# A change to a kernel

A Trainium2 kernel in Tile. Each change is traced through the code before it is run; then its result is given, and at the end why.

## The inputs

From the reference program:

~~~python
D_MODEL = 1024
BATCH = 1
SEQ = 512
DEPTH = 2
N_A = DEPTH // 2
N_B = DEPTH - N_A
POOL_WINDOWS = (2, 4, 8, 16)
N_POOL_GROUPS = len(POOL_WINDOWS)
GROUP_CH = D_MODEL // N_POOL_GROUPS
HEAD_DIM = 64
N_Q_HEADS = D_MODEL // HEAD_DIM
N_KV_HEADS = 4
Q_PER_KV = N_Q_HEADS // N_KV_HEADS
WINDOW = 128
BLOCK = 128
ROPE_THETA = 10000.0
ATTN_SCALE = 1.0 / math.sqrt(HEAD_DIM)
NEG_INF = -1e30
D_FF = 2816
CONV_WIDTH = 3
RMS_EPS = 1e-6
kernel_name = "yoco_pool_swa_sink_hybrid"
_drawn_inputs = setup_inputs
def setup_inputs(seed: int = 0) -> dict:
    key = jax.random.key(seed)
    ks = jax.random.split(key, 20)
    f32 = jnp.float32
    D, F = D_MODEL, D_FF
    HQD, HKVD = N_Q_HEADS * HEAD_DIM, N_KV_HEADS * HEAD_DIM
    def gain(k, shape):
        return 1.0 + 0.05 * jax.random.normal(k, shape, f32)
    x = jax.random.normal(ks[0], (BATCH, SEQ, D), f32)
    positions = jnp.broadcast_to(jnp.arange(SEQ, dtype=jnp.int32)[None, :], (BATCH, SEQ))
    return {
        "x": x,
        "positions": positions,
        "mix_pre_g": gain(ks[1], (DEPTH, D)),
        "mix_post_g": gain(ks[2], (DEPTH, D)),
        "pool_w": jax.random.normal(ks[3], (N_A, N_POOL_GROUPS, GROUP_CH, GROUP_CH), f32) * GROUP_CH ** -0.5,
        "pool_scale": 1.0 + 0.1 * jax.random.normal(ks[4], (N_A, D), f32),
        "kv_norm_g": gain(ks[5], (D,)),
        "w_kv": jax.random.normal(ks[6], (D, 2 * HKVD), f32) * D ** -0.5,
        "w_q": jax.random.normal(ks[7], (N_B, D, HQD), f32) * D ** -0.5,
        "w_o": jax.random.normal(ks[8], (N_B, HQD, D), f32) * HQD ** -0.5,
        "sinks": jax.random.normal(ks[9], (N_B, N_Q_HEADS), f32),
        "ffn_pre_g": gain(ks[10], (DEPTH, D)),
        "ffn_post_g": gain(ks[11], (DEPTH, D)),
        "ffn_w_in": jax.random.normal(ks[12], (DEPTH, D, 2 * F), f32) * D ** -0.5,
        "ffn_conv_w": jax.random.normal(ks[13], (DEPTH, CONV_WIDTH, 2 * F), f32) * CONV_WIDTH ** -0.5,
        "ffn_conv_b": 0.01 * jax.random.normal(ks[14], (DEPTH, 2 * F), f32),
        "ffn_w_out": jax.random.normal(ks[15], (DEPTH, F, D), f32) * F ** -0.5,
    }
def setup_inputs(seed=0):
    import zlib
    import numpy as np
    out = dict(_drawn_inputs(seed))
    spreads = {}
    factors = {'sinks': 2.681, 'ffn_conv_b': 3.54}
    for name, (base, spread) in spreads.items():
        noise = np.random.default_rng([zlib.crc32(name.encode()), seed]).standard_normal(out[name].shape)
        drawn = base * np.exp(spread * noise) if base else spread * noise
        out[name] = __import__('jax').numpy.asarray(drawn.astype(out[name].dtype))
    for name, factor in factors.items():
        out[name] = (out[name] * factor).astype(out[name].dtype)
    return out
~~~

## The kernel

This version passes the check below. Parts that the changes do not touch are left out, as marked.

~~~python
import math
from contextlib import ExitStack
import numpy as np
import concourse.bass as bass
import concourse.tile as tile
from concourse import mybir
F32 = mybir.dt.float32
F32R = mybir.dt.float32r
I32 = mybir.dt.int32
AF = mybir.ActivationFunctionType
ALU = mybir.AluOpType
PSUM = bass.MemoryType.PSUM
P = 128
S = 512
D = 1024
NB = S // P
KC = D // P
FF = 2816
NF = FF // P
NH = 16
NKV = 4
HD = 64
WINDOWS = (2, 4, 8, 16)
EPS = 1e-6
SCALE = 1.0 / math.sqrt(HD)
NEG = -1e30
THETA = 10000.0
NP = NF // 2
U_POOL = 0
U_IN = (1, 55)
U_D1 = (23, 77)
U_D2 = (34, 88)
U_K, U_V, U_Q, U_O = 45, 46, 47, 51
N_UNITS = 99
N_SLOTS = 3
W_OUT = (23, 66)
W_SHIFT = -11
C_ID = 0
C_GAIN = 128
C_LATE = C_GAIN + 24
C_MASK = C_LATE
C_FREQ = C_MASK + 256
C_CONV = C_FREQ + 32
C_END = C_CONV + 2 * 44 * 4
EDGE = max(WINDOWS)
TWO_PI = 2.0 * math.pi
MAGIC = 12582912.0
def _pieces(v, bits, n):
    out = []
    for _ in range(n - 1):
        q = 2.0 ** (math.floor(math.log2(v)) + 1 - bits)
        c = math.floor(v / q) * q
        out.append(c)
        v -= c
    out.append(float(np.float32(v)))
    return out
def build(nc, tc, ctx, a, out):
    ctx_mix = ExitStack()
    pw = ctx.enter_context(tc.tile_pool(name="pw", bufs=N_SLOTS))
    pc = ctx.enter_context(tc.tile_pool(name="pc", bufs=1))
    ps = ctx.enter_context(tc.tile_pool(name="ps", bufs=8, space=PSUM))
    pd = ctx.enter_context(tc.tile_pool(name="pd", bufs=1, space=bass.MemoryType.DRAM))
    def bank(name):
        return ps.tile([P, 512], F32, tag="ps", name=name)
    warm = pc.tile([P, P], F32, tag="t4", name="warm", bufs=3)
    nc.vector.memset(warm, 1.0)
    row = pc.tile([P, D], F32, tag="bc", name="row", bufs=2)
    nc.vector.memset(row, 0.0)
    nc.sync.dma_start(row[0:1], a["pool_scale"])
    x = [pc.tile([P, D], F32, tag="x", name=f"x{b}", bufs=4) for b in range(NB)]
    def new_xT(name):
        h = pc.tile([P, NB, KC, P], F32R, tag="xTh", name=f"xTh_{name}")
        l = pc.tile([P, NB, KC, P], F32R, tag="xTl", name=f"xTl_{name}")
        return h, l
    xT = new_xT("f0")
    for h in range(2):
        nc.sync.dma_start(x[0][:, h * 512 : (h + 1) * 512], a["x"][0][:, h * 512 : (h + 1) * 512])
    cst = pc.tile([P, C_FREQ], F32, tag="cst", name="cst")
    nc.sync.dma_start(cst[:, :C_LATE], a["cst"][:, :C_LATE])
    ident = cst[:, C_ID : C_ID + P]
    mask = cst[:, C_MASK : C_MASK + 256]
    def gain_col(which, kc):
        o = C_GAIN + which * KC + kc
        return cst[:, o : o + 1]
    convs = {}
    def load_conv(l):
        convs[l] = pc.tile([P, 44 * 4], F32, tag="conv", name=f"conv{l}")
        o = C_CONV + l * 44 * 4
        nc.sync.dma_start(convs[l], a["cst"][:, o : o + 44 * 4])
    def conv_col(l, ch, k):
        o = ch * 4 + k
        return convs[l][:, o : o + 1]
    mhalf = pc.tile([P, 1], F32, tag="mhalf", name="mhalf")
    nc.gpsimd.memset(mhalf, -0.5)
    raws, slots, homes = {}, {}, {}
    sums = [[pd.tile([P, 2048], F32, tag=f"tw{l}_{p}", name=f"tw{l}_{p}") for p in range(NP)] for l in range(2)]
    def source(i):
        for l in range(2):
            if U_D1[l] <= i < U_D1[l] + NP:
                p = i - U_D1[l]
                return [(slice(0, 512), a["ws"][W_OUT[l] + p][:, 0:512]), (slice(512, 2048), sums[l][p][:, 0:1536])]
            if U_D2[l] <= i < U_D2[l] + NP:
                p = i - U_D2[l]
                return [(slice(0, 1024), a["ws"][W_OUT[l] + p][:, 1024:2048]), (slice(1024, 1536), sums[l][p][:, 1536:2048])]
        return [(slice(0, 2048), a["ws"][i if i < U_D1[0] else i + W_SHIFT])]
    def load(i):
        if i in raws or i >= N_UNITS:
            return
        r = pw.tile([P, 2048], F32, tag="raw", name=f"raw{i}", bufs=2)
        for cols, src in source(i):
            nc.sync.dma_start(r[:, cols], src)
        raws[i] = r
    def new_slot(i):
        pool, t = homes.get(i, (pw, ""))
        return tuple(pool.tile([P, 2048], F32R, tag=n + t, name=f"{n}{i}") for n in ("wh", "wl"))
    def scale(i, q):
        load(i)
        o = C_GAIN + (1 if i >= U_Q else 2) * KC + 2 * q
        r3 = raws[i][:, q * 512 : (q + 1) * 512].rearrange("p (k c) -> p k c", k=2)
        nc.gpsimd.tensor_tensor(r3, r3, cst[:, o : o + 2].unsqueeze(2).to_broadcast([P, 2, 256]), ALU.mult)
    deferred = []
    def piece(i, q, low=None, defer=False):
        if q == 0:
            load(i)
            slots[i] = new_slot(i)
        s = slice(q * 512, (q + 1) * 512)
        r, hi, lo = raws[i][:, s], slots[i][0][:, s], slots[i][1][:, s]
        nc.scalar.copy(hi, r)
        def rest():
            (low or nc.vector).tensor_tensor(lo, r, hi.bitcast(F32), ALU.subtract)
            if q == 3:
                for k in (1, 2):
                    load(i + k)
        if defer:
            deferred.append(rest)
        else:
            rest()
    def split(i):
        if i in slots or i >= N_UNITS:
            return
        load(i)
        r = raws[i]
        if U_K <= i < U_O:
            for q in range(4):
                scale(i, q)
            for q in range(4):
                piece(i, q)
            return
        hi, lo = new_slot(i)
        w = 768 if any(u <= i < u + NP for u in U_D2) else 1024
        for h in range(2):
            s = slice(h * w, (h + 1) * w)
            nc.scalar.copy(hi[:, s], r[:, s])
            nc.vector.tensor_tensor(lo[:, s], r[:, s], hi[:, s].bitcast(F32), ALU.subtract)
        slots[i] = (hi, lo)
        for k in (1, 2):
            load(i + k)
    def ahead(i, n=N_SLOTS):
        for k in range(i, i + n):
            split(k)
    def bcast_row(ap, name):
        t = pc.tile([P, D], F32, tag="bc", name=name, bufs=2)
        nc.sync.dma_start(t, ap.partition_broadcast(P))
        return t
    def rstd_of(src, junk, name):
        ss = pc.tile([P, 4], F32, tag="ss", name=f"ss_{name}", bufs=6)
        for h in range(2):
            nc.scalar.activation(junk[:, h * 512 : (h + 1) * 512], src[h], AF.Square, scale=1.0 / math.sqrt(D),
                                 accum_out=ss[:, h : h + 1])
        return rstd_end(ss)
    def rstd_end(ss):
        nc.gpsimd.tensor_scalar(ss[:, 0:1], ss[:, 0:1], EPS, None, ALU.add)
        nc.gpsimd.tensor_tensor(ss[:, 2:3], ss[:, 0:1], ss[:, 1:2], ALU.add)
        nc.gpsimd.tensor_tensor(ss[:, 3:4], ss[:, 2:3], mhalf, ALU.pow)
        return ss[:, 3:4]
    def halves(t):
        return [t[:, h * 512 : (h + 1) * 512] for h in range(2)]
    def post_norm(b, acc, grow, name):
        t = pc.tile([P, D], F32, tag="t4", name=f"pt_{name}{b}", bufs=3)
        r = rstd_of(acc, t, f"p_{name}{b}")
        gs, ts_, xs = halves(grow), halves(t), halves(x[b])
        for h in range(2):
            nc.vector.tensor_tensor(ts_[h], acc[h], gs[h], ALU.mult)
        for h in range(2):
            nc.vector.scalar_tensor_tensor(xs[h], ts_[h], r, xs[h], ALU.mult, ALU.add)
    xna, xnr = {}, {}
    def pre_a(b):
        xna[b] = pc.tile([P, D], F32, tag="t4", name=f"xn_a{b}", bufs=3)
        xnr[b] = rstd_of(halves(x[b]), xna[b], f"n_a{b}")
    def pre_b(b):
        for h in range(2):
            nc.scalar.activation(halves(xna[b])[h], halves(x[b])[h], AF.Identity, scale=xnr[b])
    def pre_norm(b, grow, name):
        xn = pc.tile([P, D], F32, tag="t4", name=f"xn_{name}{b}", bufs=3)
        r = rstd_of(halves(x[b]), xn, f"n_{name}{b}")
        for h in range(2):
            o, i = halves(xn)[h], halves(x[b])[h]
            nc.vector.scalar_tensor_tensor(o, i, r, halves(grow)[h], ALU.mult, ALU.mult)
        return xn
    def transpose_in(b, xn, xT, name):
        for h in range(2):
            pt = bank(f"tr_{name}{b}{h}")
            for k in range(4):
                kc = h * 4 + k
                nc.tensor.transpose(pt[:, k * P : (k + 1) * P], xn[:, kc * P : (kc + 1) * P], ident)
            hi = xT[0][:, b, h * 4 : (h + 1) * 4, :].rearrange("p k t -> p (k t)")
            lo = xT[1][:, b, h * 4 : (h + 1) * 4, :].rearrange("p k t -> p (k t)")
            nc.scalar.copy(hi, pt)
            nc.vector.tensor_tensor(lo, pt, hi.bitcast(F32), ALU.subtract)
    def mm3(acc, ah, al, bh, bl, first, last):
        nc.tensor.matmul(acc, ah, bh, start=first, stop=False)
        nc.tensor.matmul(acc, ah, bl, start=False, stop=False)
        nc.tensor.matmul(acc, al, bh, start=False, stop=last)
    pm = ctx_mix.enter_context(tc.tile_pool(name="mix", bufs=1, reuse_waits="tile"))
    band = pm.tile([P, 4, 2 * P + EDGE], F32, tag="band", name="band")
# ... lines 216 to 221 left out
    post_row = bcast_row(a["mix_post_g"][0], "mpost0")
# ... lines 223 to 229 left out
    def keep_busy(n):
        for _ in range(n):
            nc.tensor.matmul(scratch[:, :P], warm, warm, start=True, stop=True)
    keep_busy(13)
    wp = pm.tile([P, 8, 256], F32, tag="wp", name="wp")
    xns, xnf = {}, {}
    def mix_norm(b):
        xm = pm.tile([P, D], F32, tag="xm", name=f"xm{b}", bufs=NB)
        r = rstd_of(halves(x[b]), xm, f"m{b}")
        for h in range(2):
            nc.vector.tensor_scalar(halves(xm)[h], halves(x[b])[h], r, None, ALU.mult)
        xns[b] = xm
    parts = [pm.tile([P, D], F32R, tag=f"row{i}", name=f"row{i}") for i in range(2)]
    one = pm.tile([P, P], F32R, tag="one", name="one")
    def mix_row():
        nc.vector.tensor_copy(one, warm)
        nc.scalar.copy(parts[0], row)
        nc.vector.tensor_tensor(parts[1], row, parts[0].bitcast(F32), ALU.subtract)
    def mix_weights():
        for h in range(2):
            for i in range(2):
                nc.tensor.matmul(scale_row[h], one, parts[i][:, h * 512 : (h + 1) * 512], start=i == 0, stop=i == 1)
        pr = raws[U_POOL]
        for c in range(8):
            g = c // 2
            nc.vector.scalar_tensor_tensor(wp[:, c, :], pr[:, c * 256 : (c + 1) * 256], gain_col(0, c),
                                           scale_row[g // 2][:, (g % 2) * 256 : (g % 2 + 1) * 256], ALU.mult, ALU.mult)
    def mix_pool(b):
        d = pm.tile([P, D], F32, tag="d", name=f"d{b}", bufs=2)
# ... lines 259 to 272 left out
    def mix_map(b, d):
        acc = [bank(f"my{b}{h}") for h in range(2)]
        for g in range(4):
            o = acc[g // 2][:, (g % 2) * 256 : (g % 2) * 256 + 256]
            for k in range(2):
                c = g * 2 + k
                nc.tensor.matmul(o, d[:, c * P : (c + 1) * P], wp[:, c, :], start=k == 0, stop=k == 1)
        return acc
    def mix_post(b, acc):
        post_norm(b, acc, post_row, "m0")
    def mix_pre(b):
        xnf[b] = pre_norm(b, pre_row, "f0")
    def mix_T(b):
        transpose_in(b, xnf[b], xT, "f0")
    def low(i, q):
        piece(i, q, nc.gpsimd)
# ... lines 289 to 321 left out
    def start0():
        yield 0, (0, 2)
        mix_T(2)
        yield 1, (0, 2), (0,)
        mix_T(3)
        ctx_mix.close()
        yield 1, (0, 2), (1,)
        ahead(U_IN[0])
        rope_tables()
        yield 0, (2, 4)
        yield 1, (2, 4)
    sin_t = pc.tile([P, NB, 32], F32, tag="sin", name="sin_t")
    cos_t = pc.tile([P, NB, 32], F32, tag="cos", name="cos_t")
    def rope_tables():
        small = pc.tile([P, 32 + 2 * NB], F32, tag="t4", name="freq", bufs=3)
# ... lines 337 to 339 left out
        rp = pc.tile([P, 4, NB, 32], F32, tag="t4", name="rope_tmp", bufs=3)
# ... lines 341 to 350 left out
        src = ang
# ... lines 352 to 358 left out
        nc.scalar.activation(sin_t, r, AF.Sin)
        nc.vector.scalar_tensor_tensor(ang, r, -1.0, r, ALU.mult, ALU.max)
        nc.vector.tensor_scalar(ang, ang, -1.0, math.pi / 2, ALU.mult, ALU.add)
        nc.scalar.activation(cos_t, ang, AF.Sin)
    def up(l, xT, j, accs, blks, sides=(0, 1)):
        hi, lo = slots[U_IN[l] + j]
        hi4 = hi.rearrange("p (k s c) -> p k s c", k=KC, s=2)
        lo4 = lo.rearrange("p (k s c) -> p k s c", k=KC, s=2)
        if j not in accs:
            accs[j] = [bank(f"u{l}_{j}_{s}") for s in range(2)]
        b0, b1 = blks
        for s in sides:
            o = accs[j][s][:, b0 * P : b1 * P].rearrange("p (b t) -> p b t", t=P)
            for k in range(KC):
                mm3(o, hi4[:, k, s, :], lo4[:, k, s, :],
                    xT[0][:, b0:b1, k, :], xT[1][:, b0:b1, k, :], k == 0, k == KC - 1)
    def ffn_start(l, xT, parts):
        accs = {}
        for j, *part in parts:
            up(l, xT, j, accs, *part)
        return accs
    def ffn(l, xT, accs, post_row):
        with tc.tile_pool(name=f"ffn{l}", bufs=1, reuse_waits="tile") as pf:
            G2 = pf.tile([P, NP, 3, 256], F32, tag="G2", name=f"G2_{l}")
            with tc.tile_pool(name=f"ffn{l}a", bufs=1, reuse_waits="tile") as p1:
                first(l, xT, accs, p1, G2)
                X, Z = pass1(l, p1, G2)
            with tc.tile_pool(name=f"ffn{l}b", bufs=1, reuse_waits="tile") as p2:
                pass2(l, p2, G2, X, Z, post_row)
    g_parts, G1s = {}, {}
    def first(l, xT, accs, p1, G2):
        G1 = G1s[l] = p1.tile([P, NP * 768 + 256], F32, tag="G1", name=f"G1_{l}")
        def w4(name, dt=F32):
            return p1.tile([P, 1024], dt, tag="w4", name=name, bufs=5)
        def conv(t, u, ch):
            nc.scalar.activation(t, u, AF.Identity, bias=conv_col(l, ch, 3), scale=conv_col(l, ch, 2))
            nc.vector.scalar_tensor_tensor(t[:, 1:], u[:, : S - 1], conv_col(l, ch, 1), t[:, 1:], ALU.mult, ALU.add)
            nc.vector.scalar_tensor_tensor(t[:, 2:], u[:, : S - 2], conv_col(l, ch, 0), t[:, 2:], ALU.mult, ALU.add)
        def act(j):
            p, odd = divmod(j, 2)
            t = w4(f"t_{l}_{j}")
            tg, tv = halves(t)
            conv(tg, accs[j][0], j)
            nc.scalar.activation(tg, tg, AF.Gelu_apprx_tanh)
            conv(tv, accs[j][1], NF + j)
            o = p * 768 + 512
            if odd:
                g, tg, tv = G2[:, p, 0:3:2, :], *(v.rearrange("p (h t) -> p h t", h=2) for v in (tg, tv))
            else:
                g = G1[:, o : o + 512]
            nc.vector.tensor_tensor(g, tg, tv, ALU.mult)
        def g_sums(p):
            o = p * 768
            s2, a11, s1 = (G1[:, o + k * 256 : o + (k + 1) * 256] for k in (1, 2, 3))
            nc.gpsimd.tensor_tensor(s1, s1, G2[:, p, 2, :], ALU.add)
            nc.gpsimd.tensor_tensor(s2, s1, a11, ALU.subtract)
            nc.gpsimd.tensor_tensor(G2[:, p, 1, :], G2[:, p, 0, :], s2, ALU.subtract)
        def w_sums(p):
            q = [w4(f"q{l}_{p}_{i}") for i in range(2)]
            for i in range(2):
                nc.sync.dma_start(q[i], a["ws"][W_OUT[l] + p][:, i * 1024 : (i + 1) * 1024])
            (b11, b12), (b21, b22) = halves(q[0]), halves(q[1])
            nc.gpsimd.tensor_tensor(b22, b22, b12, ALU.subtract)
            nc.gpsimd.tensor_tensor(b12, b12, b11, ALU.subtract)
            nc.gpsimd.tensor_tensor(b11, b11, b22, ALU.add)
            nc.gpsimd.tensor_tensor(b21, b21, b11, ALU.subtract)
            nc.sync.dma_start(sums[l][p][:, 0:1024], q[0])
            nc.sync.dma_start(sums[l][p][:, 1024:1536], b22)
            nc.sync.dma_start(sums[l][p][:, 1536:2048], b21)
        def split1(p):
            o = p * 768
            nc.vector.tensor_tensor(G1[:, o : o + 256], G2[:, p, 2, :], G1[:, o + 256 : o + 512], ALU.subtract)
            h, lo = w4(f"gh_{l}_{p}", F32R), w4(f"gl_{l}_{p}", F32R)
            nc.scalar.copy(h, G1[:, o : o + 1024])
            nc.vector.tensor_tensor(lo, G1[:, o : o + 1024], h.bitcast(F32), ALU.subtract)
            g_parts[l, 1, p] = (h, lo)
        g_parts[l, 1] = split1
        for j in range(NF):
            if j >= len(accs):
                up(l, xT, j, accs, (0, NB))
            if j % 2 == 0:
                w_sums(j // 2)
            if j == NF - 1:
                split1(0)
            act(j)
            if j % 2:
                g_sums(j // 2)
            ahead(U_IN[l] + j)
    def product(l, n, p, gq, wq, accs, is_, start, stop):
        hi, lo = slots[(U_D1, U_D2)[n - 1][l] + p]
        gh, gl = g_parts[l, n, p]
        ws = slice(wq * 512, (wq + 1) * 512)
        for i in is_:
            gs = slice(gq * 256 + i * P, gq * 256 + (i + 1) * P)
            mm3(accs[i], gh[:, gs], gl[:, gs], hi[:, ws], lo[:, ws], start, stop)
    def pass1(l, p1, G2):
        split1 = g_parts[l, 1]
        X = {q: [bank(f"dn{l}_{q}_{i}") for i in range(2)] for q in (1, 6, 5, 7)}
        of = {1: (2, 0), 6: (1, 1), 5: (3, 2), 7: (0, 3)}
        NT = 2
        for p in range(NP - NT):
            split1(p + 1)
            for q in of:
                product(l, 1, p, *of[q], X[q], (0, 1), p == 0, False)
            ahead(U_D1[l] + p)
        split1(NP - 1)
        for q in of:
            for p in range(NP - NT, NP):
                product(l, 1, p, *of[q], X[q], (0, 1), False, p == NP - 1)
        Z12 = pc.tile([P, D], F32, tag="bc", name=f"Z12_{l}", bufs=2)
        zz = pc.tile([P, 4 * D], F32, tag="xTh", name=f"Z_{l}")
        Z = {"12": halves(Z12), "21": halves(zz[:, 0:D]), "22": halves(zz[:, D : 2 * D]),
             "11": halves(zz[:, 2 * D : 3 * D]), "junk": halves(zz[:, 3 * D :])}
        return X, Z
    def pass2(l, p2, G2, X, Z, post_row):
        order = (2, 3, 0, 1)
        def split2(p):
            h, lo = (p2.tile([P, 768], F32R, tag="g3", name=f"{n}2_{l}_{p}", bufs=6) for n in ("gh", "gl"))
            g = G2[:, p, :, :].rearrange("p q t -> p (q t)")
            nc.scalar.copy(h, g)
            nc.vector.tensor_tensor(lo, g, h.bitcast(F32), ALU.subtract)
            g_parts[l, 2, p] = (h, lo)
        for p in range(NP):
            if p % 5 in (0, 4):
                homes[U_D2[l] + p] = (p2, "b" if p % 5 == 0 else "a")
        split(U_D2[l])
        split2(0)
        for i in range(2):
            nc.scalar.copy(Z["11"][i], X[1][i])
            nc.vector.tensor_tensor(Z["21"][i], Z["11"][i], X[6][i], ALU.add)
        split(U_D2[l] + 1)
        split2(1)
        for i in range(2):
            nc.vector.tensor_tensor(Z["12"][i], Z["21"][i], X[5][i], ALU.add)
        for q in (2, 3, 4):
            X[q] = [bank(f"dn{l}_{q}_{i}") for i in range(2)]
        of = {2: (0, 0), 3: (1, 1), 4: (2, 2)}
        acc = {2: X[2], 3: X[3], 4: X[4]}
        gains = halves(post_row)
        ss = {}
        def square(b, h, src, junk):
            if b not in ss:
                ss[b] = pc.tile([P, 4], F32, tag="ss", name=f"ss_p_f{l}{b}", bufs=6)
            nc.scalar.activation(junk, src, AF.Square, scale=1.0 / math.sqrt(D), accum_out=ss[b][:, h : h + 1])
        def between(p):
            if p in (1, 2):
                i = p - 1
                nc.vector.tensor_tensor(Z["22"][i], Z["12"][i], X[7][i], ALU.add)
                nc.vector.tensor_tensor(Z["21"][i], Z["21"][i], X[7][i], ALU.add)
                square(2 + i, 1, Z["22"][i], Z["junk"][i])
                nc.vector.tensor_tensor(Z["22"][i], Z["22"][i], gains[1], ALU.mult)
        NT = 3
        for p in range(NP - NT):
            split2(p + 2)
            for q in of:
                product(l, 2, p, *of[q], acc[q], (0, 1), p == 0, False)
            between(p)
            ahead(U_D2[l] + p, N_SLOTS + 2)
        split2(NP - 1)
        ahead(U_D2[l] + NP - NT, N_SLOTS + 2)
        for k, b in enumerate(order):
            i = b % 2
            for q in (4,) if b >= 2 else (3, 2):
                for p in range(NP - NT, NP):
                    product(l, 2, p, *of[q], acc[q], (i,), False, p == NP - 1)
            if b >= 2:
                t = [Z["21"][i], Z["22"][i]]
                nc.vector.tensor_tensor(t[0], t[0], X[4][i], ALU.add)
                square(b, 0, t[0], Z["junk"][i])
                nc.vector.tensor_tensor(t[0], t[0], gains[0], ALU.mult)
            else:
                t = [Z["11"][i], Z["12"][i]]
                for h in (1, 0):
                    nc.vector.tensor_tensor(t[h], t[h], X[2 + h][i], ALU.add)
                    square(b, h, t[h], Z["junk"][i])
                    nc.vector.tensor_tensor(t[h], t[h], gains[h], ALU.mult)
            r = rstd_end(ss[b])
            for h in range(2):
                xs = halves(x[b])[h]
                nc.vector.scalar_tensor_tensor(xs, t[h], r, xs, ALU.mult, ALU.add)
                if l == 1:
                    nc.sync.dma_start(out[b][:, h * 512 : (h + 1) * 512], xs)
            if l == 0:
                if k > 0:
                    pre_a(order[k - 1])
                if k > 1:
                    pre_b(order[k - 2])
    accs = ffn_start(0, xT, start0())
    post_row = bcast_row(a["ffn_post_g"][0], "fpost0")
    ffn(0, xT, accs, post_row)
    load_conv(1)
    xTa = new_xT("a")
    with tc.tile_pool(name="att", bufs=1, reuse_waits="tile") as pa:
        kT = [pa.tile([P, NKV, S], F32R, tag=f"kT{i}", name=f"kT{i}") for i in range(2)]
        V = [pa.tile([P, NB, 256], F32R, tag=f"V{i}", name=f"V{i}") for i in range(2)]
        sink = pa.tile([P, NH], F32, tag="sink", name="sink")
        nc.sync.dma_start(sink, a["sinks"][0].partition_broadcast(P))
        nsink = pa.tile([P, NH], F32, tag="nsink", name="nsink")
        nc.gpsimd.tensor_scalar(nsink, sink, -1.0, None, ALU.mult)
        tab = pa.tile([P, 1], F32, tag="tab", name="tab")
        pa.tile([P, 88], F32, tag="space1", name="space1")
        def proj(u, b, name):
            hi, lo = slots[u]
            hi3 = hi.rearrange("p (k c) -> p k c", k=KC)
            lo3 = lo.rearrange("p (k c) -> p k c", k=KC)
            acc = bank(name)
            for k in range(KC):
                mm3(acc[:, 0:256], xTa[0][:, b, k, :], xTa[1][:, b, k, :], hi3[:, k, :], lo3[:, k, :], k == 0, k == KC - 1)
            return acc
        def rotate(acc, b, name):
            q4 = acc[:, 0:256].rearrange("p (h s c) -> p h s c", h=4, s=2)
            A = pa.tile([P, 4, 2, 32], F32, tag="rA", name=f"rA_{name}", bufs=2)
            B = pa.tile([P, 4, 2, 32], F32, tag="rB", name=f"rB_{name}", bufs=2)
            q8 = acc[:, 0:256].rearrange("p (h c) -> p h c", c=32)
            cb = cos_t[:, b, :].unsqueeze(1).to_broadcast([P, 8, 32])
            sb = sin_t[:, b, :].unsqueeze(1).to_broadcast([P, 8, 32])
            nc.vector.tensor_tensor(A.rearrange("p h s c -> p (h s) c"), q8, cb, ALU.mult)
            nc.vector.tensor_tensor(B.rearrange("p h s c -> p (h s) c"), q8, sb, ALU.mult)
            nc.gpsimd.tensor_tensor(A[:, :, 0, :], A[:, :, 0, :], B[:, :, 1, :], ALU.subtract)
            nc.gpsimd.tensor_tensor(A[:, :, 1, :], A[:, :, 1, :], B[:, :, 0, :], ALU.add)
            return A.rearrange("p h s c -> p h (s c)")
        def k_block(b):
            R = rotate(proj(U_K, b, f"kp{b}"), b, f"k{b}")
            st = pa.tile([P, 4, 2, HD], F32, tag="st", name=f"kst{b}", bufs=3)
            nc.scalar.copy(st, R.unsqueeze(2).to_broadcast([P, 4, 2, HD]))
            return st
        def k_T(b, st):
            pt = bank(f"kt{b}")
            for h in range(4):
                nc.tensor.transpose(pt[:, h * P : (h + 1) * P], st[:, h, :, :].rearrange("p s c -> p (s c)"), ident)
            hi, lo = (kT[i][:, :, b * P : (b + 1) * P] for i in range(2))
            pv = pt.rearrange("p (h t) -> p h t", h=4)
            nc.scalar.copy(hi, pv)
            nc.vector.tensor_tensor(lo, pv, hi.bitcast(F32), ALU.subtract)
        def v_block(b):
            acc = proj(U_V, b, f"vp{b}")
            nc.scalar.copy(V[0][:, b, :], acc[:, 0:256])
            nc.vector.tensor_tensor(V[1][:, b, :], acc[:, 0:256], V[0][:, b, :].bitcast(F32), ALU.subtract)
        def q_proj(g, b):
            return proj(U_Q + g, b, f"qp{g}{b}")
        def q_parts(g, b, R):
            st = pa.tile([P, 4, 2, HD], F32R, tag="st", name=f"qst{g}{b}", bufs=3)
            nc.scalar.copy(st[:, :, 0, :], R)
            return st
        def q_low(st, R):
            nc.gpsimd.tensor_tensor(st[:, :, 1, :], R, st[:, :, 0, :].bitcast(F32), ALU.subtract)
        def q_T(g, b, st):
            pt = bank(f"qt{g}{b}")
            for h in range(4):
                nc.tensor.transpose(pt[:, h * P : (h + 1) * P],
                                    st[:, h, :, :].rearrange("p s c -> p (s c)").bitcast(F32), ident)
            qT = pa.tile([P, 512], F32R, tag="qT", name=f"qT{g}{b}", bufs=2)
            nc.scalar.copy(qT, pt)
            return qT
        def scores(g, b, qT, between):
# ... lines 614 to 617 left out
            Pt = pc.tile([P, 4, 256], F32, tag="t4", name=f"P{g}{b}", bufs=3)
            st = pa.tile([P, 3, 4], F32, tag="stat", name=f"stat{g}{b}", bufs=3)
# ... lines 620 to 643 left out
        def sink_exp(st):
            nc.scalar.activation(st[:, 2, :], st[:, 2, :], AF.Exp)
        def add_sink(st):
            nc.gpsimd.tensor_tensor(st[:, 1, :], st[:, 1, :], st[:, 2, :], ALU.add)
        def normalise(Pt, st, w):
            dn = st[:, 1, :]
            nc.vector.reciprocal(dn, dn)
            for h in range(4):
                eng = nc.gpsimd if h == 3 else nc.vector
                eng.tensor_scalar(Pt[:, h, 0:w], Pt[:, h, 0:w], dn[:, h : h + 1], None, ALU.mult)
        def p_T(g, b, Pt):
            nk = 1 if b == 0 else 2
            res = []
            for i in range(nk):
# ... lines 658 to 660 left out
                hi = pa.tile([P, 512], F32R, tag="PTh", name=f"PTh{g}{b}{i}", bufs=4)
                lo = pa.tile([P, 512], F32R, tag="PTl", name=f"PTl{g}{b}{i}", bufs=4)
                nc.scalar.copy(hi, pt)
                nc.vector.tensor_tensor(lo, pt, hi.bitcast(F32), ALU.subtract)
                res.append((hi, lo))
            return res
        o32 = {}
        def pv(g, b, PT):
            nk = len(PT)
            acc = bank(f"pv{g}{b}")
            cs = slice((g // 2) * P, (g // 2 + 1) * P)
            for i in range(nk):
                kb = b + 1 - nk + i
                mm3(acc, V[0][:, kb, cs], V[1][:, kb, cs], PT[i][0], PT[i][1], i == 0, i == nk - 1)
            key = (g // 2, b)
            if key not in o32:
                o32[key] = pa.tile([P, 512], F32, tag="o32", name=f"o32_{g // 2}{b}", bufs=8)
            rs = slice((g % 2) * HD, (g % 2 + 1) * HD)
            nc.scalar.copy(o32[key][rs], acc[rs])
        kst = {}
        homes[U_Q + 1] = homes[U_O + 2] = (pa, "c")
        transpose_in(2, xna[2], xTa, "a")
        pre_b(0)
        pre_a(1)
        kst[2] = k_block(2)
        v_block(2)
        transpose_in(3, xna[3], xTa, "a")
        pre_b(1)
        kst[3] = k_block(3)
        transpose_in(0, xna[0], xTa, "a")
        v_block(3)
        k_T(2, kst[2])
        kst[0] = k_block(0)
        transpose_in(1, xna[1], xTa, "a")
        k_T(3, kst[3])
        split(U_Q)
        nc.scalar.activation(tab, mhalf, AF.Exp)
        v_block(0)
        split(U_Q + 1)
        kst[1] = k_block(1)
        v_block(1)
        acc, xnf = {}, {}
        def o_split(pair, b):
            t = o32[pair, b]
            if pair:
                hi, lo = (pa.tile([P, 512], F32R, tag=n, name=f"{n}o{b}", bufs=4) for n in ("PTh", "PTl"))
            else:
                hl = pc.tile([P, D], F32R, tag="bc", name=f"o_parts{b}", bufs=2)
                hi, lo = halves(hl)
            nc.scalar.copy(hi, t)
            nc.vector.tensor_tensor(lo, t, hi.bitcast(F32), ALU.subtract)
            return hi, lo
        def o_proj(pair, b, o, hs=(0, 1)):
            hi, lo = o
            for h in hs:
                if pair == 0:
                    acc.setdefault(b, []).append(bank(f"op{b}{h}"))
                for i in range(4):
                    wh, wl = slots[U_O + pair * 2 + i // 2]
                    ns = slice((i % 2) * 1024 + h * 512, (i % 2) * 1024 + (h + 1) * 512)
                    mm3(acc[b][h], hi[:, i * P : (i + 1) * P], lo[:, i * P : (i + 1) * P], wh[:, ns], wl[:, ns],
                        pair == 0 and i == 0, pair == 1 and i == 3)
        steps = [(g, b) for g in range(NKV) for b in range(NB)]
        rot, qst, qTs, Ps, PTs = {}, {}, {}, {}, {}
        n_s = len(steps)
        todo = [[(U_Q + 2 + i // 4, i % 4)] for i in range(8)]
# ... lines 727 to 731 left out
        def q_rot(i):
            g, b = steps[i]
            return rotate(rot[i], b, f"q{g}{b}")
        pa.tile([P, 80], F32, tag="space2", name="space2")
        rot[0] = q_proj(*steps[0])
        R = q_rot(0)
# ... lines 738 to 740 left out
        R = q_rot(1)
# ... lines 742 to 748 left out
        for i in range(n_s + 3):
            if i + 2 < n_s:
                R = q_rot(i + 2)
            if i < n_s:
                for k, t in enumerate(todo[i]):
                    piece(*t, nc.gpsimd if k and i < n_s - 3 else nc.vector, defer=True)
                def between():
                    if i + 1 < n_s:
                        qTs[i + 1] = q_T(*steps[i + 1], qst[i + 1])
                    if i + 2 < n_s:
                        qst[i + 2] = q_parts(*steps[i + 2], R)
# ... lines 760 to 786 left out
        post_row = bcast_row(a["mix_post_g"][1], "mpost1")
        pre_row = bcast_row(a["ffn_pre_g"][1], "fpre1")
        xT = new_xT("f1")
# ... lines 790 to 801 left out
    def start1():
        transpose_in(2, xnf[2], xT, "f1")
        yield 0, (0, 2)
        transpose_in(3, xnf[3], xT, "f1")
        ahead(U_IN[1])
        yield 1, (0, 2)
        yield 0, (2, 4)
        yield 1, (2, 4)
    post_row = bcast_row(a["ffn_post_g"][1], "fpost1")
    accs = ffn_start(1, xT, start1())
    ffn(1, xT, accs, post_row)
def _band():
    s = np.arange(P)[:, None]
    t = np.arange(P)[None, :]
    out = []
    for w in WINDOWS:
        inside = (s <= t) & (s > t - w)
        diag = np.where(inside, 1.0 / w, 0.0) - (s == t)
        sub = np.where(s - P > t - w, 1.0 / w, 0.0)
        first = np.where(inside, 1.0 / np.minimum(t + 1, w), 0.0) - (s == t)
        out.append(np.concatenate([diag, sub[:, :EDGE], first], axis=1))
    return np.stack(out, axis=1).astype(np.float32)
def _constants():
    qi = np.arange(P)[:, None]
    kj = np.arange(2 * P)[None, :]
    rel = P + qi - kj
    mask = np.where((rel >= 0) & (rel < P), 0.0, NEG).astype(np.float32)
    freq = np.float32(1.0) / np.power(np.float32(THETA), np.arange(0, HD, 2, dtype=np.float32) / np.float32(HD))
    freq = np.broadcast_to(freq.astype(np.float32), (P, HD // 2))
    return np.eye(P, dtype=np.float32), mask, freq
def _layout(i):
    def cols(v):
        return v.reshape(KC, P).T
    conv = np.concatenate([i["ffn_conv_w"], i["ffn_conv_b"][:, None]], axis=1)
    conv = conv.reshape(2, 4, 2 * NF, P).transpose(3, 0, 2, 1).reshape(P, -1)
    ident, mask, freq = _constants()
    gains = [cols(i["mix_pre_g"][0]), cols(i["mix_pre_g"][1]), cols(i["kv_norm_g"])]
    cst = np.concatenate([ident] + gains + [mask, freq, conv], axis=1)
    def w_in(l):
        return i["ffn_w_in"][l].reshape(KC, P, 2, NF, P).transpose(3, 1, 0, 2, 4).reshape(NF, P, 2048)
    def w_out(l):
        return i["ffn_w_out"][l].reshape(NF // 2, 2, P, D).transpose(0, 2, 1, 3).reshape(NF // 2, P, 2048)
    def rows(w):
        return w.reshape(KC, P, -1, 256).transpose(2, 1, 0, 3).reshape(-1, P, 2048)
# ... lines 846 to 848 left out
    ws = np.concatenate([pool, w_in(0), w_out(0), rows(i["w_kv"]), rows(i["w_q"][0]), w_o, w_in(1), w_out(1)])
# ... lines 850 to 861 left out
ORDERED = {mybir.EngineType.PE, mybir.EngineType.Activation, mybir.EngineType.DVE, mybir.EngineType.Pool}
def kernel(**inputs):
# ... lines 864 to 867 left out
    for name, v in _layout({k: np.asarray(v) for k, v in inputs.items()}).items():
        v = np.ascontiguousarray(v)
        arrays[f"in_{name}_dram"] = v
        aps[name] = nc.dram_tensor(f"in_{name}_dram", v.shape, mybir.dt.from_np(v.dtype), kind="ExternalInput").ap()
    out = nc.dram_tensor("out_0_dram", (NB, P, D), F32, kind="ExternalOutput").ap()
# ... lines 873 to 878 left out
~~~

## The check

Each version is built for the chip and then run in the instruction-level simulator with its race detector on. The run must end, and the outputs must be finite and agree with the reference within bounds. A version can fail by a data race, a semaphore race, a deadlock, NaN or inf, wrong values, a read of memory that it has not written, or a refusal by the build. The simulator fills memory that was never written with NaN and refuses most reads of bytes that still belong to an earlier tile. Tile gives a tile its slot at its first write; tiles of one tag take their slots in the order in which the code first writes them, while other ready work may be reordered; a deadlock over slots is found when the kernel is built.

## Change 1, to the kernel above

~~~diff
--- before.py
+++ after.py
@@ -27,14 +27,15 @@
 THETA = 10000.0
 NP = NF // 2
 U_POOL = 0
-U_IN = (1, 55)
-U_D1 = (23, 77)
-U_D2 = (34, 88)
-U_K, U_V, U_Q, U_O = 45, 46, 47, 51
-N_UNITS = 99
+U_IN = (1, 53)
+U_D1 = (23, 75)
+U_D2 = (34, 86)
+U_D3 = (37, 89)
+U_K, U_V, U_Q, U_O = 43, 44, 45, 49
+N_UNITS = 95
 N_SLOTS = 3
 W_OUT = (23, 66)
-W_SHIFT = -11
+W_SHIFT = -9
 C_ID = 0
 C_GAIN = 128
 C_LATE = C_GAIN + 24
@@ -93,26 +94,47 @@
     mhalf = pc.tile([P, 1], F32, tag="mhalf", name="mhalf")
     nc.gpsimd.memset(mhalf, -0.5)
     raws, slots, homes = {}, {}, {}
-    sums = [[pd.tile([P, 2048], F32, tag=f"tw{l}_{p}", name=f"tw{l}_{p}") for p in range(NP)] for l in range(2)]
+    def dram(name, n, dt=F32):
+        return pd.tile([P, n], dt, tag=name, name=name)
+    sums = [[dram(f"t{l}_{p}", 1536) for p in range(NP)] for l in range(2)]
+    sums4 = [[dram(f"t4_{l}_{m}", 2048) for m in range(3)] for l in range(2)]
+    ready = {i: [dram(f"{n}{i}", 2048) for n in ("hi", "lo")] for i in (U_K, U_V, U_Q, U_Q + 1)}
     def source(i):
         for l in range(2):
-            if U_D1[l] <= i < U_D1[l] + NP:
+            if U_D1[l] <= i < U_D2[l]:
                 p = i - U_D1[l]
-                return [(slice(0, 512), a["ws"][W_OUT[l] + p][:, 0:512]), (slice(512, 2048), sums[l][p][:, 0:1536])]
-            if U_D2[l] <= i < U_D2[l] + NP:
-                p = i - U_D2[l]
-                return [(slice(0, 1024), a["ws"][W_OUT[l] + p][:, 1024:2048]), (slice(1024, 1536), sums[l][p][:, 1536:2048])]
-        return [(slice(0, 2048), a["ws"][i if i < U_D1[0] else i + W_SHIFT])]
+                return 2048, [(0, a["ws"][W_OUT[l] + p][:, 0:512]), (512, sums[l][p][:, :])]
+            if U_D2[l] <= i < U_D3[l]:
+                m = i - U_D2[l]
+                n = min(NP - 4 * m, 4) * 512
+                return n, [(0, sums4[l][m][:, 0:n])]
+            if U_D3[l] <= i < U_D3[l] + 6:
+                m = i - U_D3[l]
+                q = range(2 * m, min(2 * m + 2, NP))
+                return len(q) * 1024, [((p % 2) * 1024, a["ws"][W_OUT[l] + p][:, 1024:2048]) for p in q]
+        return 2048, [(0, a["ws"][i if i < U_D1[0] else i + W_SHIFT])]
     def load(i):
-        if i in raws or i >= N_UNITS:
+        if i in raws or i in ready or i >= N_UNITS:
             return
         r = pw.tile([P, 2048], F32, tag="raw", name=f"raw{i}", bufs=2)
-        for cols, src in source(i):
-            nc.sync.dma_start(r[:, cols], src)
+        for o, src in source(i)[1]:
+            nc.sync.dma_start(r[:, o : o + src.shape[1]], src)
         raws[i] = r
     def new_slot(i):
         pool, t = homes.get(i, (pw, ""))
         return tuple(pool.tile([P, 2048], F32R, tag=n + t, name=f"{n}{i}") for n in ("wh", "wl"))
+    def prepare(i, h):
+        r = pc.tile([P, 1024], F32, tag="t4", name=f"r{i}_{h}", bufs=3)
+        hi = pc.tile([P, 1024], F32R, tag="t4", name=f"h{i}_{h}", bufs=3)
+        s = slice(h * 1024, (h + 1) * 1024)
+        nc.sync.dma_start(r, a["ws"][i + W_SHIFT][:, s])
+        for k in range(4):
+            c = slice(k * 256, (k + 1) * 256)
+            g = gain_col(1 if i >= U_Q else 2, h * 4 + k)
+            nc.scalar.activation(hi[:, c], r[:, c], AF.Identity, scale=g)
+            nc.vector.scalar_tensor_tensor(r[:, c].bitcast(F32R), r[:, c], g, hi[:, c].bitcast(F32), ALU.mult, ALU.subtract)
+        nc.sync.dma_start(ready[i][0][:, s], hi.bitcast(F32))
+        nc.sync.dma_start(ready[i][1][:, s], r)
     def scale(i, q):
         load(i)
         o = C_GAIN + (1 if i >= U_Q else 2) * KC + 2 * q
@@ -138,6 +160,13 @@
     def split(i):
         if i in slots or i >= N_UNITS:
             return
+        if i in ready:
+            slots[i] = new_slot(i)
+            for t, src in zip(slots[i], ready[i]):
+                nc.sync.dma_start(t.bitcast(F32), src)
+            for k in (1, 2):
+                load(i + k)
+            return
         load(i)
         r = raws[i]
         if U_K <= i < U_O:
@@ -147,9 +176,10 @@
                 piece(i, q)
             return
         hi, lo = new_slot(i)
-        w = 768 if any(u <= i < u + NP for u in U_D2) else 1024
-        for h in range(2):
-            s = slice(h * w, (h + 1) * w)
+        n = source(i)[0]
+        w = min(n, 1024) if n != 1536 else 768
+        for o in range(0, n, w):
+            s = slice(o, o + w)
             nc.scalar.copy(hi[:, s], r[:, s])
             nc.vector.tensor_tensor(lo[:, s], r[:, s], hi[:, s].bitcast(F32), ALU.subtract)
         slots[i] = (hi, lo)
@@ -382,9 +412,9 @@
             G2 = pf.tile([P, NP, 3, 256], F32, tag="G2", name=f"G2_{l}")
             with tc.tile_pool(name=f"ffn{l}a", bufs=1, reuse_waits="tile") as p1:
                 first(l, xT, accs, p1, G2)
-                X, Z = pass1(l, p1, G2)
+                X = pass1(l)
             with tc.tile_pool(name=f"ffn{l}b", bufs=1, reuse_waits="tile") as p2:
-                pass2(l, p2, G2, X, Z, post_row)
+                pass2(l, p2, G2, X, post_row)
     g_parts, G1s = {}, {}
     def first(l, xT, accs, p1, G2):
         G1 = G1s[l] = p1.tile([P, NP * 768 + 256], F32, tag="G1", name=f"G1_{l}")
@@ -424,7 +454,7 @@
             nc.gpsimd.tensor_tensor(b21, b21, b11, ALU.subtract)
             nc.sync.dma_start(sums[l][p][:, 0:1024], q[0])
             nc.sync.dma_start(sums[l][p][:, 1024:1536], b22)
-            nc.sync.dma_start(sums[l][p][:, 1536:2048], b21)
+            nc.sync.dma_start(sums4[l][p // 4][:, (p % 4) * 512 : (p % 4 + 1) * 512], b21)
         def split1(p):
             o = p * 768
             nc.vector.tensor_tensor(G1[:, o : o + 256], G2[:, p, 2, :], G1[:, o + 256 : o + 512], ALU.subtract)
@@ -438,116 +468,168 @@
                 up(l, xT, j, accs, (0, NB))
             if j % 2 == 0:
                 w_sums(j // 2)
-            if j == NF - 1:
-                split1(0)
+            if j >= NF - 2:
+                split1(j - (NF - 2))
             act(j)
+            if l == 0 and 3 <= j < 11:
+                prepare((U_K, U_V, U_Q, U_Q + 1)[(j - 3) // 2], (j - 3) % 2)
             if j % 2:
                 g_sums(j // 2)
             ahead(U_IN[l] + j)
-    def product(l, n, p, gq, wq, accs, is_, start, stop):
-        hi, lo = slots[(U_D1, U_D2)[n - 1][l] + p]
-        gh, gl = g_parts[l, n, p]
-        ws = slice(wq * 512, (wq + 1) * 512)
+    def product(unit, w, g, go, acc, is_, start, stop):
+        hi, lo = slots[unit]
+        ws = slice(w, w + 512)
         for i in is_:
-            gs = slice(gq * 256 + i * P, gq * 256 + (i + 1) * P)
-            mm3(accs[i], gh[:, gs], gl[:, gs], hi[:, ws], lo[:, ws], start, stop)
-    def pass1(l, p1, G2):
+            gs = slice(go + i * P, go + (i + 1) * P)
+            mm3(acc[i], g[0][:, gs], g[1][:, gs], hi[:, ws], lo[:, ws], start, stop)
+    def pass1(l):
         split1 = g_parts[l, 1]
         X = {q: [bank(f"dn{l}_{q}_{i}") for i in range(2)] for q in (1, 6, 5, 7)}
-        of = {1: (2, 0), 6: (1, 1), 5: (3, 2), 7: (0, 3)}
+        of = {1: (0, 512), 6: (512, 256), 5: (1024, 768), 7: (1536, 0)}
         NT = 2
+        def make(q, p):
+            w, go = of[q]
+            product(U_D1[l] + p, w, g_parts[l, 1, p], go, X[q], (0, 1), p == 0, p == NP - 1)
         for p in range(NP - NT):
-            split1(p + 1)
+            split1(p + 2)
             for q in of:
-                product(l, 1, p, *of[q], X[q], (0, 1), p == 0, False)
+                make(q, p)
             ahead(U_D1[l] + p)
-        split1(NP - 1)
         for q in of:
             for p in range(NP - NT, NP):
-                product(l, 1, p, *of[q], X[q], (0, 1), False, p == NP - 1)
+                make(q, p)
+        return X
+    def pass2(l, p2, G2, X, post_row):
         Z12 = pc.tile([P, D], F32, tag="bc", name=f"Z12_{l}", bufs=2)
         zz = pc.tile([P, 4 * D], F32, tag="xTh", name=f"Z_{l}")
-        Z = {"12": halves(Z12), "21": halves(zz[:, 0:D]), "22": halves(zz[:, D : 2 * D]),
-             "11": halves(zz[:, 2 * D : 3 * D]), "junk": halves(zz[:, 3 * D :])}
-        return X, Z
-    def pass2(l, p2, G2, X, Z, post_row):
-        order = (2, 3, 0, 1)
-        def split2(p):
-            h, lo = (p2.tile([P, 768], F32R, tag="g3", name=f"{n}2_{l}_{p}", bufs=6) for n in ("gh", "gl"))
-            g = G2[:, p, :, :].rearrange("p q t -> p (q t)")
-            nc.scalar.copy(h, g)
-            nc.vector.tensor_tensor(lo, g, h.bitcast(F32), ALU.subtract)
-            g_parts[l, 2, p] = (h, lo)
-        for p in range(NP):
-            if p % 5 in (0, 4):
-                homes[U_D2[l] + p] = (p2, "b" if p % 5 == 0 else "a")
-        split(U_D2[l])
-        split2(0)
+        Z = {"11": halves(zz[:, 0:D]), "12": halves(Z12), "21": halves(zz[:, D : 2 * D]), "22": halves(zz[:, 2 * D : 3 * D])}
+        gains = halves(post_row)
+        G = {}
+        def split2(n, m):
+            k = min(4 if n == 2 else 2, NP - (4 if n == 2 else 2) * m)
+            h, lo = (p2.tile([P, 1024], F32R, tag="g", name=f"{c}{n}_{l}_{m}", bufs=5) for c in ("gh", "gl"))
+            if n == 2:
+                g = G2[:, 4 * m : 4 * m + k, 2, :]
+                o = [t[:, : k * 256].rearrange("p (k t) -> p k t", t=256) for t in (h, lo)]
+            else:
+                g = G2[:, 2 * m : 2 * m + k, 0:2, :].rearrange("p k q t -> p k (q t)")
+                o = [t[:, : k * 512].rearrange("p (k t) -> p k t", t=512) for t in (h, lo)]
+            nc.scalar.copy(o[0], g)
+            nc.vector.tensor_tensor(o[1], g, o[0].bitcast(F32), ALU.subtract)
+            G[n, m] = (h, lo)
+        homes[U_D2[l] + 1] = homes[U_D3[l] + 2] = homes[U_D3[l] + 5] = (p2, "x")
+        homes[U_D3[l]] = homes[U_D3[l] + 4] = (p2, "y")
+        todo = [(2, 0), (2, 1), (2, 2), *((3, m) for m in range(6))]
+        def soon(k):
+            if k < len(todo):
+                n, m = todo[k]
+                split((U_D2 if n == 2 else U_D3)[l] + m)
+                split2(n, m)
+            elif k < len(todo) + 2 and l == 0:
+                split(U_K + k - len(todo))
+        def add(z, i, q):
+            nc.vector.tensor_tensor(Z[z][i], Z[z][i], X[q][i], ALU.add)
+        soon(0)
         for i in range(2):
             nc.scalar.copy(Z["11"][i], X[1][i])
             nc.vector.tensor_tensor(Z["21"][i], Z["11"][i], X[6][i], ALU.add)
-        split(U_D2[l] + 1)
-        split2(1)
+        soon(1)
         for i in range(2):
             nc.vector.tensor_tensor(Z["12"][i], Z["21"][i], X[5][i], ALU.add)
-        for q in (2, 3, 4):
+        for q in (4, 2, 3):
             X[q] = [bank(f"dn{l}_{q}_{i}") for i in range(2)]
-        of = {2: (0, 0), 3: (1, 1), 4: (2, 2)}
-        acc = {2: X[2], 3: X[3], 4: X[4]}
-        gains = halves(post_row)
-        ss = {}
-        def square(b, h, src, junk):
+        ss, rs = {}, {}
+        def square(z, i, q):
+            b, h = i + (2 if z[0] == "2" else 0), int(z[1]) - 1
             if b not in ss:
                 ss[b] = pc.tile([P, 4], F32, tag="ss", name=f"ss_p_f{l}{b}", bufs=6)
-            nc.scalar.activation(junk, src, AF.Square, scale=1.0 / math.sqrt(D), accum_out=ss[b][:, h : h + 1])
-        def between(p):
-            if p in (1, 2):
-                i = p - 1
-                nc.vector.tensor_tensor(Z["22"][i], Z["12"][i], X[7][i], ALU.add)
-                nc.vector.tensor_tensor(Z["21"][i], Z["21"][i], X[7][i], ALU.add)
-                square(2 + i, 1, Z["22"][i], Z["junk"][i])
-                nc.vector.tensor_tensor(Z["22"][i], Z["22"][i], gains[1], ALU.mult)
-        NT = 3
-        for p in range(NP - NT):
-            split2(p + 2)
-            for q in of:
-                product(l, 2, p, *of[q], acc[q], (0, 1), p == 0, False)
-            between(p)
-            ahead(U_D2[l] + p, N_SLOTS + 2)
-        split2(NP - 1)
-        ahead(U_D2[l] + NP - NT, N_SLOTS + 2)
-        for k, b in enumerate(order):
-            i = b % 2
-            for q in (4,) if b >= 2 else (3, 2):
-                for p in range(NP - NT, NP):
-                    product(l, 2, p, *of[q], acc[q], (i,), False, p == NP - 1)
-            if b >= 2:
-                t = [Z["21"][i], Z["22"][i]]
-                nc.vector.tensor_tensor(t[0], t[0], X[4][i], ALU.add)
-                square(b, 0, t[0], Z["junk"][i])
-                nc.vector.tensor_tensor(t[0], t[0], gains[0], ALU.mult)
-            else:
-                t = [Z["11"][i], Z["12"][i]]
-                for h in (1, 0):
-                    nc.vector.tensor_tensor(t[h], t[h], X[2 + h][i], ALU.add)
-                    square(b, h, t[h], Z["junk"][i])
-                    nc.vector.tensor_tensor(t[h], t[h], gains[h], ALU.mult)
+            nc.scalar.activation(X[q][i], Z[z][i], AF.Square, scale=1.0 / math.sqrt(D), accum_out=ss[b][:, h : h + 1])
+        def gain(z, i):
+            nc.vector.tensor_tensor(Z[z][i], Z[z][i], gains[int(z[1]) - 1], ALU.mult)
+        def update(b):
             r = rstd_end(ss[b])
             for h in range(2):
                 xs = halves(x[b])[h]
-                nc.vector.scalar_tensor_tensor(xs, t[h], r, xs, ALU.mult, ALU.add)
+                nc.vector.scalar_tensor_tensor(xs, Z[f"{b // 2 + 1}{h + 1}"][b % 2], r, xs, ALU.mult, ALU.add)
                 if l == 1:
                     nc.sync.dma_start(out[b][:, h * 512 : (h + 1) * 512], xs)
+        def then(f, b):
             if l == 0:
-                if k > 0:
-                    pre_a(order[k - 1])
-                if k > 1:
-                    pre_b(order[k - 2])
+                f(b)
+        for m in range(3):
+            for p in range(4 * m, min(4 * m + 4, NP)):
+                product(U_D2[l] + m, (p % 4) * 512, G[2, m], (p % 4) * 256, X[4], (0, 1), p == 0, p == NP - 1)
+            soon(m + 2)
+            if m < 2:
+                nc.vector.tensor_tensor(Z["22"][m], Z["12"][m], X[7][m], ALU.add)
+                add("21", m, 7)
+                square("22", m, 7)
+        soon(5)
+        of = {3: (512, 256), 2: (0, 0)}
+        def make(q, p, is_):
+            w, go = of[q]
+            o = p % 2
+            product(U_D3[l] + p // 2, o * 1024 + w, G[3, p // 2], o * 512 + go, X[q], is_, p == 0, p == NP - 1)
+        NT = 3
+        for p in range(NP - NT):
+            for q in of:
+                make(q, p, (0, 1))
+            if p == 0:
+                for i in range(2):
+                    add("21", i, 4)
+                    square("21", i, 4)
+                for i in range(2):
+                    gain("22", i)
+                    gain("21", i)
+            if p == 1:
+                update(2)
+                then(pre_a, 2)
+            if p == 2:
+                update(3)
+                then(pre_a, 3)
+            if p == 3:
+                then(pre_b, 2)
+            if p == 4:
+                then(pre_b, 3)
+                then(to_attention, 2)
+            if p == 6:
+                then(to_attention, 3)
+            if p % 2:
+                soon(p // 2 + 6)
+        for k in (10, 11):
+            soon(k)
+        for i in range(2):
+            for q in of:
+                for p in range(NP - NT, NP):
+                    make(q, p, (i,))
+        add("12", 0, 3)
+        square("12", 0, 3)
+        add("11", 0, 2)
+        square("11", 0, 2)
+        gain("12", 0)
+        gain("11", 0)
+        add("12", 1, 3)
+        square("12", 1, 3)
+        update(0)
+        then(pre_a, 0)
+        gain("12", 1)
+        add("11", 1, 2)
+        square("11", 1, 2)
+        gain("11", 1)
+        then(pre_b, 0)
+        update(1)
+        then(pre_a, 1)
+        then(pre_b, 1)
     accs = ffn_start(0, xT, start0())
     post_row = bcast_row(a["ffn_post_g"][0], "fpost0")
+    nxt = {}
+    def to_attention(b):
+        if "xT" not in nxt:
+            nxt["xT"] = new_xT("a")
+        transpose_in(b, xna[b], nxt["xT"], "a")
     ffn(0, xT, accs, post_row)
     load_conv(1)
-    xTa = new_xT("a")
+    xTa = nxt["xT"]
     with tc.tile_pool(name="att", bufs=1, reuse_waits="tile") as pa:
         kT = [pa.tile([P, NKV, S], F32R, tag=f"kT{i}", name=f"kT{i}") for i in range(2)]
         V = [pa.tile([P, NB, 256], F32R, tag=f"V{i}", name=f"V{i}") for i in range(2)]
@@ -679,22 +761,17 @@
             nc.scalar.copy(o32[key][rs], acc[rs])
         kst = {}
         homes[U_Q + 1] = homes[U_O + 2] = (pa, "c")
-        transpose_in(2, xna[2], xTa, "a")
-        pre_b(0)
-        pre_a(1)
         kst[2] = k_block(2)
+        kst[3] = k_block(3)
         v_block(2)
-        transpose_in(3, xna[3], xTa, "a")
-        pre_b(1)
-        kst[3] = k_block(3)
-        transpose_in(0, xna[0], xTa, "a")
+        k_T(2, kst[2])
+        to_attention(0)
         v_block(3)
-        k_T(2, kst[2])
-        kst[0] = k_block(0)
-        transpose_in(1, xna[1], xTa, "a")
         k_T(3, kst[3])
+        to_attention(1)
         split(U_Q)
         nc.scalar.activation(tab, mhalf, AF.Exp)
+        kst[0] = k_block(0)
         v_block(0)
         split(U_Q + 1)
         kst[1] = k_block(1)
~~~

### Trace

1. Hunks in order, without judgement.
- Constants: K, V, Q and O move down by 2, layer 1 by 2, `U_D3` is new, `W_SHIFT` becomes -9.
- `sums` shrinks to 1536 columns. `sums4` and `ready` are new DRAM tiles. `source` returns a length and offsets.
- `prepare` is new: two `t4` tiles, Activation, Vector and DMA. `split` gets a `ready` branch and a width from `source`.
- `w_sums` sends b21 to `sums4`. `split1` runs one pair earlier (tag `w4`, 5 slots).
- `product` and `pass1` take column offsets. `pass2` is rewritten: tag `g` with 5 slots, homes x and y, squares into PSUM, `to_attention` called inside.
- Attention: `xTa = nxt["xT"]`, with transposes 2 and 3 moved into pass 2.

2. Do the unit numbers agree? Layer 0: D1 is 23..33, D2 34..36, D3 37..42, K at 43. `i + W_SHIFT` gives 34 for K, the row after 1+22+11, which is what 45-11 gave. Layer 1: `U_IN[1]`=53 gives row 44, and the old 55-11 also gives 44. D1 is 75, D2 86, D3 89, the end 95. These agree.

3. Is every staged byte written before it is read? `sums4[l][m]` takes 512 columns per p; m=2 receives p=8,9,10, and `n = min(11-8, 4)*512` = 1536. D3 m=5 holds only p=10, so n=1024. `split` takes w=1024 for 2048 and 1024, and 768 for 1536. `prepare` runs for j=3..10, eight calls, covering four units times two halves. Its c slices cover 1024 columns, and gain columns h*4+k match 256 columns per k. `hi` and `r` are wholly written. Nothing is left unwritten here.

4. Operands of `prepare`: Activation Identity with a [P,1] SBUF scale, then Vector `scalar_tensor_tensor` with a [P,1] scalar and two SBUF inputs at partition 0. Neither touches PSUM, and no quadrants differ. In pass 2, `square` writes F32 to PSUM through Activation, which the Trainium skill's PSUM page allows for 4-byte types. These are legal.

5. `w4` slots. Near the end of `first`: q0, q1, gh0, gl0, t20 fill five; gh1 and gl1 reuse the q slots, and t21 the t20 slot. At p=0 `split1(2)` writes gh2 into t21's slot, and gl2 needs gh0 or gl0. Their last readers are the p=0 products, later in program order but on PE. Those need unit 23, split at j=20 by `ahead(21)`, and the pairs made earlier. So Vector waits for PE, and PE does not wait for that Vector write. A middle trip p=4: gl6 waits for product 4, whose unit 27 was split by `ahead(25)` at p=2. The last, p=8: gl10 waits for product 8, unit 31, split at p=6. There is a stall, no cycle.

6. Does `split1(1)` at j=21 spoil G1? It writes G1[768:1024], the s1 of pair 0, after `split1(0)` copied it at j=20. Pair 10 is first read by `split1(10)` at p=8, after `g_sums(10)`. Sound.

7. Factors. Old {1:(2,0), 6:(1,1), 5:(3,2), 7:(0,3)} times 512 and 256 gives w 0,512,1024,1536 with go 512,256,768,0; the new dictionary says the same. In pass 2, product 4 takes G2[...,2,:] with b21, 2 takes G2 index 0 with w=0, and 3 takes index 1 with w=512, as before. The Z sums keep their order: Z12 is made from Z21 before X7 is added to Z21, and `square("22", m, 7)` overwrites X7[m] after both reads.

8. Pass 2 weight slots. pw takes D2+0, D2+2, D3+1, D3+3, K, V; x takes D2+1, D3+2, D3+5; y takes D3+0, D3+4. `soon(5)` puts D3+2 into x after all D2 products. `soon(7)` at p=3 puts D3+4 into y after p=0,1. `soon(8)` at p=5 puts D3+5 into x after p=4,5. K needs an early unit gone, V needs D3+1, used at p=2,3. All earlier readers precede in program order.

9. Tag `g`, five slots. `soon(5)` makes the (3,2) pair with (3,0) and (3,1) live: the sixth waits for PE products p=0,1, which need D3+0, already split, and X3 and X2 banks freed by the Z adds. At p=5 `soon(8)` waits for products 6,7, which stand behind the transposes of block 2; those need X7's or X4's banks, released by the squares, and xna[2]. By itself this resolves.

10. SBUF: p2 is 32 KiB of x and y plus five 4 KiB tiles = 53248 bytes. p1 is 34816 + 20480 = 55296. The region does not grow.

11. Who owns `xTh` when `to_attention(2)` runs? `zz = pc.tile([P, 4 * D], F32, tag="xTh", ...)` takes it in pass 2, and `pc` has `bufs=1` with no override on that line or in `new_xT`. One slot. At l=0, p=4, `nxt["xT"] = new_xT("a")` asks for `xTh` again, and `transpose_in` writes `hi = xT[0][:, b, ...]` with `nc.scalar.copy(hi, pt)`. That first write needs zz released.

12. When is zz released? Its accessors go on after p=4: `add("11", 0, 2)`, `square("11", 0, 2)`, `gain("11", 0)`, and the last is `update(1)` reading Z["11"][1]. The old code called `new_xT("a")` after `ffn` returned, so all of these came first. Now the Activation copy for block 2 waits for zz's release, which waits for `square("11", 0, 2)`, an Activation instruction behind that copy. On Vector, the `lo` subtraction reads `hi` and stands before `add("11", 0, 2)`. Both engines close a cycle when kept in program order.

13. Could reordering break the cycle? The late Z work does not consume xTh_a, and two plus two tr banks fit in those of X7 and X4, so the dataflow alone has no cycle. But `ORDERED` names PE, Activation, DVE and Pool, which points to program order per engine; the lines that use it are left out (`kernel`). With order kept, nothing can pass the copy. Were zz's late work allowed to pass it, the run could end.

14. Attention: `kst[2]` and `kst[3]` read xTa blocks 2 and 3, and blocks 0 and 1 are transposed before `k_block(0)` and `k_block(1)`. xna[0] and xna[1] are produced before. `split(U_Q)` and `split(U_Q + 1)` use `ready`. No fault is seen.

15. Weighing: step 12 is the one fault: two tiles that need the single `xTh` slot with overlapping lives, on in-order engines. Numbers, operands and other tags hold. The forecast is that the build will find a slot deadlock when the first write of xTh_a cannot be placed; the residual doubt is the unseen use of `ORDERED`.

Verdict before the run: it deadlocks (chance of passing: 9 in 100).

### Result

The version deadlocked.

~~~text
DeadlockException: Deadlock detected!
Tile raw48_3465 (needed by I-3466, InstDMACopy from kernel.py::121) is waiting for a slot of tag 'raw' of pool 'pw' (bufs=2); all of that tag's slots are held by raw42_2987, raw47_3398.
Tile xTh_a_3055 (needed by I-3062, InstTensorCopy from kernel.py::238) is waiting for a slot of tag 'xTh' of pool 'pc' (bufs=1); all of that tag's slots are held by Z_0_2773.
If the tiles on a line above must be live at the same time, raise bufs= for their tag or give some of them another tag.
  line 950, in kernel: with tile.TileContext(nc, schedule_with_timeline_sim=True) as tc:
~~~

## Trying a fix

Steps 11 and 12 found it: `xTh_a_3055` waits for `Z_0_2773` in the single `xTh` slot. `raw48` waits behind it, since `raw42` is read in `soon(8)`, after the blocked copy. Z needs its own space in `p2`, which dropping home "y" makes.

~~~diff
--- before.py
+++ after.py
@@ -502,5 +502,5 @@
     def pass2(l, p2, G2, X, post_row):
         Z12 = pc.tile([P, D], F32, tag="bc", name=f"Z12_{l}", bufs=2)
-        zz = pc.tile([P, 4 * D], F32, tag="xTh", name=f"Z_{l}")
+        zz = p2.tile([P, 3 * D], F32, tag="zz", name=f"Z_{l}")
         Z = {"11": halves(zz[:, 0:D]), "12": halves(Z12), "21": halves(zz[:, D : 2 * D]), "22": halves(zz[:, 2 * D : 3 * D])}
         gains = halves(post_row)
@@ -519,5 +519,4 @@
             G[n, m] = (h, lo)
         homes[U_D2[l] + 1] = homes[U_D3[l] + 2] = homes[U_D3[l] + 5] = (p2, "x")
-        homes[U_D3[l]] = homes[U_D3[l] + 4] = (p2, "y")
         todo = [(2, 0), (2, 1), (2, 2), *((3, m) for m in range(6))]
         def soon(k):
~~~

`xTh` is then free once `first` ends. `p2` holds 16384 + 20480 + 12288 = 49152 bytes, below the 55296 of `p1`. In `pw`, units 37 and 41 replace 33 and 37, K replaces 38 and V replaces 40, each after its products in program order. The `g` slots wait for PE work that does not itself wait for those writes, and the banks for earlier Activation and Vector work. The new risks are the overlay of Z on tiles of `p1` and a fault that the deadlock hid. Chance of passing: 82 in 100.

The patched version passed the check.

The pass confirms that Z no longer holds `xTh` when `new_xT("a")` needs it, and that no other fault appears in the check; the patched version was not run on a chip. The patch cures the fault for the check. It gives up home "y", so units 37 and 41 at layer 0, and 89 and 93 at layer 1, share the three `pw` slots. Neither hunk was tested alone.

## Why change 1 failed

The deciding rule, from the message and the code, is that one slot cannot serve a new tile before the old tile's last access, and that access stood later in the code than the new tile's first write, on engines that also run that write or work that waits for it. That the late work could not pass the blocked copy is inferred, since the lines that use `ORDERED` are left out. The kernel before the change called `new_xT("a")` after `ffn` returned, so every access to Z came first in the code.

On a chip. The build stops while the instructions are being ordered, so no program exists and nothing reaches a chip.

The trace in hindsight. Steps 11 and 12 decided it and hold. The sums of step 10 recount to 53248 and 55296 bytes, and the slot walk of step 5 holds.

Step 13 rested on left-out lines: it took program order from the name `ORDERED`, whose use is not printed. The result bears the forecast out, since the build stopped with `Z_0` unreleased, but it does not show how `ORDERED` is used. The trace did not name the `raw` wait. It named no second fault, and the pass of the patched version showed none. The waits on `g` and `w4` that it judged harmless did not come up in the message or in that run, while the walk of home "y" in step 8 no longer applies there.

To carry over. When the first write of a tile is moved earlier into a phase, list the current holder of its tag and find that holder's last access in code order. With one slot, that access must be able to run without the moved write, neither needing its data nor standing behind it, or behind work that waits for it, on an engine kept in order. Placing the access earlier in the code is the simple way. An access that stands later in the code can still be sound, as the products of step 5 are, when it waits for nothing that the moved write holds up.
